# A change to a kernel

A Trainium2 kernel in Tile. Each change is traced through the code before it is run; then its result is given, and at the end why.

## The inputs

From the reference program:

~~~python
D_MODEL = 1024
BATCH = 1
SEQ = 512
DEPTH = 2
N_EVEN = (DEPTH + 1) // 2
N_ODD = DEPTH // 2
M_WIDTH = D_MODEL // 2
M_HEADS = 4
M_HEAD_DIM = M_WIDTH // M_HEADS
M_CONV = 4
QKV_BLOCK = 4
M_CHUNK = 64
S_WIDTH = D_MODEL // 2
S_GROUP = 16
S_GROUPS = S_WIDTH // S_GROUP
S_STATE = 64
DT_MIN = 1e-3
DT_MAX = 1e-1
IN_EVEN = 2 * M_WIDTH + S_WIDTH
MIX_EVEN = M_WIDTH + S_WIDTH
H_EXPAND = 128
H_HEADS = D_MODEL // H_EXPAND
H_WIDTH = H_HEADS * H_EXPAND
H_CHUNK = 64
IN_ODD = 4 * H_WIDTH
D_FF = -(-8 * D_MODEL // (3 * 256)) * 256
EPS = 1e-6
kernel_name = 'hybrid_mlstm_s5_hgrn2_trunk'
~~~

The reference program's inputs, by name, type and shape:

~~~text
x: float32 [1, 512, 1024]
norm_g: float32 [2, 4, 1024]
ab_w_in: float32 [1, 1024, 1536]
ab_conv_w: float32 [1, 4, 512]
ab_conv_b: float32 [1, 512]
ab_wq: float32 [1, 128, 4, 4]
ab_wk: float32 [1, 128, 4, 4]
ab_wv: float32 [1, 128, 4, 4]
ab_w_if: float32 [1, 1536, 8]
ab_b_if: float32 [1, 8]
ab_mh_gain: float32 [1, 512]
ab_skip: float32 [1, 512]
ab_a_re: float32 [1, 32, 64]
ab_a_im: float32 [1, 32, 64]
ab_log_dt: float32 [1, 32]
ab_b_re: float32 [1, 32, 64, 16]
ab_b_im: float32 [1, 32, 64, 16]
ab_c_re: float32 [1, 32, 16, 64]
ab_c_im: float32 [1, 32, 16, 64]
ab_d: float32 [1, 512]
ab_w_glu: float32 [1, 512, 512]
ab_b_glu: float32 [1, 512]
ab_w_out: float32 [1, 1024, 1024]
c_w_in: float32 [1, 1024, 4096]
c_lb_raw: float32 [2, 1024]
c_g_gain: float32 [1, 1024]
c_w_out: float32 [1, 1024, 1024]
ffn_w1: float32 [2, 1024, 2816]
ffn_w3: float32 [2, 1024, 2816]
ffn_w2: float32 [2, 2816, 1024]
~~~

## The kernel

This version passes the check below. Parts that the changes do not touch are left out, as marked.

~~~python
from contextlib import ExitStack
import numpy as np
import concourse.bacc as bacc
import concourse.bass as bass
import concourse.tile as tile
from concourse import mybir
from concourse.bass_utils import run_bass_kernel_spmd
F32 = mybir.dt.float32
F32R = mybir.dt.float32r
BF16 = mybir.dt.bfloat16
AF = mybir.ActivationFunctionType
ALU = mybir.AluOpType
PSUM = bass.MemoryType.PSUM
T = 512
D = 1024
KD = 8
# ... lines 17 to 28 left out
BANKS = {"mm": 4, "s": 2, "m": 2}
def table(**k):
    r, o = {}, 0
    for n, w in k.items():
        r[n] = (o, w)
        o += w
# ... lines 35 to 41 stand in the diff
        self.fr = dict(pe=0.0, v=0.0, a=0.0, g=0.0, d=0.0)
        self.tasks = []
        self.ev = {}
        self.n = 0
        self.table = None
        self.w = 0.0
        self.alone = False
    def spawn(self, gen, wake=0.0, prio=1):
        self.n += 1
        self.tasks.append([wake, prio, self.n, gen, None, None, 0.0])
    SLACK = 1.8
    def on(self, eng, t=0.0):
        return ["v" if eng == "tt" and self.alone else eng.replace("tt", "g"), t]
    def signal(self, key, t):
        self.ev[key] = t
    def run(self):
        while self.tasks:
            now = self.fr["pe"]
# ... lines 60 to 91 left out
    def _go(self, eng, after, cost):
        s = max(self.fr[eng], after, self.w)
        if eng == "v" and cost < 0.15 and after == 0.0:
            cost += 0.06
        self.fr[eng] = s + cost
        self.done = s + cost + self.LAT[eng]
        return self.done
# ... lines 99 to 102 left out
            n *= s
        return n
    def mm(self, out, lhsT, rhs, start=True, stop=True, after=0.0, beside=False):
# ... lines 106 to 112 stand in the diff
    def act(self, out, in_, func=AF.Copy, scale=1.0, bias=0.0, after=0.0):
        x = (0 if isinstance(scale, float) else 0.093) + (0 if isinstance(bias, float) else 0.093)
        t = self.SETS.get(func, self.table)
        if t != self.table:
            self.table = t
            self.nc.scalar.preload_act_table_set(t)
            self.fr["a"] = max(self.fr["a"], self.w) + 1.29
        self.nc.scalar.activation(out=out, in_=in_, func=func, scale=scale, bias=bias)
        return self._go("a", after, self._n(out) / 1200.0 + 0.08 + x)
    def tt(self, out, in0, in1, op, after=0.0, eng="v"):
        n = self._n(out)
        if eng == "v" or self.alone and op != ALU.pow:
            self.nc.vector.tensor_tensor(out=out, in0=in0, in1=in1, op=op)
            return self._go("v", after, n / 960.0 + 0.07)
        self.nc.gpsimd.tensor_tensor(out=out, in0=in0, in1=in1, op=op)
        return self._go("g", after, n * (0.00176 if op == ALU.mult and len(in0.shape) > 2 else 0.0022) + (0.2 + 0.17 * n if op == ALU.pow else 0.1))
    def ts(self, out, in0, s1, op0, s2=None, op1=ALU.bypass, after=0.0, eng="v"):
        n = self._n(out)
        e = self.nc.vector if eng == "v" else self.nc.gpsimd
        e.tensor_scalar(out=out, in0=in0, scalar1=s1, scalar2=s2, op0=op0, op1=op1)
        return self._go(eng, after, n / 1530.0 + (0.065 if isinstance(s1, float) else 0.12) if eng == "v" else n * 0.00096 + 0.1)
    def stt(self, out, in0, scalar, in1, op0, op1, after=0.0):
        self.nc.vector.scalar_tensor_tensor(out=out, in0=in0, scalar=scalar, in1=in1, op0=op0, op1=op1)
        return self._go("v", after, self._n(out) / 960.0 + 0.13)
    def scan(self, out, d0, d1, op0, op1, after=0.0):
        self.nc.vector.tensor_tensor_scan(out, d0, d1, 0.0, op0, op1)
        return self._go("v", after, self._n(out) / 480.0 + 0.07)
    def zero(self, out, value=0.0):
        self.nc.gpsimd.memset(out, value)
        return self._go("g", 0.0, self._n(out) * 0.0009 + 0.05)
    def dma(self, out, in_, after=0.0, mb=0.0):
# ... lines 144 to 146 left out
class Weights:
# ... lines 148 to 151 left out
        self.S, self.pool, self.chunks = S, pool, chunks
# ... lines 153 to 155 left out
    def load(self, i, after=0.0):
# ... lines 157 to 161 left out
        ts = []
# ... lines 163 to 168 left out
    def task(self):
        S = self.S
        ring = []
        for i in range(len(self.chunks)):
# ... lines 173 to 191 left out
            r, n, ts = self.raw.pop(i)
# ... lines 193 to 213 left out
class Kernel:
    def __init__(self, ctx, tc, a, out):
        self.ctx, self.tc, self.nc, self.a, self.out = ctx, tc, tc.nc, a, out
        self.S = Sched(tc.nc)
        self.cst = ctx.enter_context(tc.tile_pool(name="cst", bufs=1))
        self.per = ctx.enter_context(tc.tile_pool(name="per", bufs=1))
        self.wp = ctx.enter_context(tc.tile_pool(name="wp", bufs=1))
        self.ps = ctx.enter_context(tc.tile_pool(name="ps", bufs=4, space=PSUM))
        self.nbank = dict.fromkeys(BANKS, 0)
        self.X = self.per.tile([128, KD, 516], F32, name="X")
# ... lines 224 to 238 left out
    def alloc(self, tag):
        return (yield from self.allocs(tag, 1))[0]
    def allocs(self, tag, count):
        n0 = self.nbank[tag]
        self.nbank[tag] += count
        r = []
        for n in range(n0, n0 + count):
            if n >= BANKS[tag]:
                yield ("free", tag, n - BANKS[tag])
            r.append((self.ps.tile([128, 512], F32, name=f"b{tag}{n}", tag=tag, bufs=BANKS[tag]), ("free", tag, n)))
        return r
    def free(self, key):
        self.S.signal(key, self.S.done)
# ... lines 252 to 260 left out
    def pt(self, tag, shape=(128, 512), dt=F32, bufs=1):
        return self.per.tile(list(shape), dt, name=tag, tag=tag, bufs=bufs)
    def consts(self):
        S, nc, c = self.S, self.nc, self.cst
        p1 = c.tile([128, P1["n"]], F32, name="p1")
        p2 = c.tile([128, P2["n"]], F32, name="p2")
# ... lines 267 to 270 left out
        self.p2 = lambda n: get(p2, P2, n)
        self.ng = self.p1("ng").rearrange("p (l i k) -> p l i k", l=2, i=4)
        self.sel = self.p1("sel")
        self.ident, self.tri = self.p2("ident"), self.p2("tri")
# ... lines 275 to 296 left out
        S.spawn(late(), prio=0)
        S.nc.scalar.preload_act_table_set(S.SETS[AF.Sin])
        S.table = S.SETS[AF.Sin]
        self.mean = c.tile([128, 1], F32, name="mean")
        self.one = c.tile([128, 1], F32, name="one")
# ... lines 302 to 304 left out
        ps = self.ps.tile([128, 512], F32, name="warm", tag="m", bufs=BANKS["m"])
# ... lines 306 to 310 left out
    def rstd_cols(self, accs, nt, after=0.0):
        S = self.S
# ... lines 313 to 329 left out
    def rstd_rows(self, q, nt, tag, strided=False, after=0.0):
        S = self.S
        yield "p2"
        yield after
        ps, key = yield from self.alloc("m")
# ... lines 335 to 347 left out
    def prod(self, ps, chunk, xh, xl, ks, cols, first=True, last=True, kofs=0):
        S = self.S
# ... lines 350 to 361 left out
        S = self.S
        i = self.W.take()
        yield ("w", i)
        ps, key = yield from self.alloc("mm")
# ... lines 366 to 374 left out
        S.spawn(self.evac(evac(ps, slice(0, T), t), key), wake=t, prio=1.3)
    def start4(self, evacs, ready):
        S = self.S
# ... lines 378 to 382 left out
        for hf in range(2):
# ... lines 384 to 397 left out
    def out_phase(self, xh, xl, nk, src, dst, gi=None, nxt=None, need=None, k0=0):
        S = self.S
# ... lines 400 to 412 left out
        def ev(ps, cols, t, m):
# ... lines 414 to 416 left out
            hf = cols.start // 256
# ... lines 418 to 427 left out
            elif not alone:
                sq = self.pt(f"n{2 + m % 2}")
                t = S.act(sq[:, cols], self.y[m][:, cols], AF.Square, after=t)
                t = S.tt(acc[:, cols], acc[:, cols], sq[:, cols], ALU.add, after=t, eng="v" if m >= KD - 2 else "g")
            else:
                sq = self.rj if m == KD - 1 else self.pt("n4")
# ... lines 434 to 445 left out
        ids = [self.W.take() for _ in range(m0, KD)]
        for hf in range(2):
            cols = slice(256 * hf, 256 * hf + 256)
            for j, i in enumerate(ids):
                yield ("w", i)
                ps, key = yield from self.alloc("mm")
                for t in self.prod(ps[:, 0:256], i, xh, xl, range(k0, k0 + nk), cols, kofs=k0):
                    yield 0
                S.spawn(self.evac(ev(ps[:, 0:256], cols, t, m0 + j), key), wake=t)
                if hf == 1:
                    self.W.release(i)
    def junction(self, accs, cols, gi, nxt):
        S = self.S
        hf = cols.start // 256
        l, i = gi
        q, t = yield from self.rstd_cols([a[:, cols] for a in accs], 2, after=S.cur[0])
        rb, t = yield from self.rstd_rows(q, 2, self.rj[:, cols] if nxt or not hf else None, after=t)
        if nxt and hf == 0:
# ... lines 464 to 470 stand in the diff
            yield from self.finish(rb, cols, t)
            S.signal(("half", gi), t)
            return
        tk, low = [0.0] * KD, [None] * KD
        for k in range(KD + 2):
            yield t
            if k < KD:
                if hf == 0:
# ... lines 479 to 481 left out
                tk[k] = S.stt(tmp, self.y[k][:, cols], self.ng[:, l, i, k:k + 1], rb, ALU.mult, ALU.mult, after=t)
            if 0 < k <= KD:
                j = k - 1
                xk = self.x[j][:, cols]
                tmp = self.jt[j % 4 // 2][:, 256 * (j % 2):256 * (j % 2) + 256]
                tk[j] = S.tt(xk, xk, tmp, ALU.add, after=tk[j])
                low[j] = self.operand(j, cols, nxt, tk[j])
            if k > 1:
# ... lines 490 to 497 stand in the diff
            tk = []
            for j in (k, k + 1):
                yield t
                xk, tmp = self.x[j][:, cols], self.fin[j][:, cols]
                tk.append((xk, tmp, S.tt(tmp, self.y[j][:, cols], rb, ALU.mult, after=t)))
            for (xk, tmp, t1), eng in zip(tk, "gg" if k == 2 else "gv"):
                t1 = S.tt(xk, xk, tmp, ALU.add, after=t1, eng=eng)
            S.dma(self.out[:, k:k + 2, cols], self.X[:, k:k + 2, cols], after=max(S.fr["g"], t1), mb=0.26)
            t = max(t, S.fr["v"] - 0.6)
    def operand(self, k, cols, nxt, tk):
        S = self.S
        xk = self.x[k][:, cols]
# ... lines 510 to 528 stand in the diff
        self.xl = [None] * KD
        for k in range(KD):
            yield ("x", k)
            g = self.ng[:, nxt[0], nxt[1], k:k + 1]
            h = self.xh[k] = self.pt(f"xh{k}", dt=F32R)
            l = self.xl[k] = self.pt(f"xl{k}", dt=F32R)
            t = S.act(h, self.x[k], scale=g, after=self.tx[k])
            yield t
            t = S.stt(l, self.x[k], g, h.bitcast(F32), ALU.mult, ALU.subtract, after=t)
            S.signal((nxt, k, 1), t)
            S.spawn(self.square(k, nxt), prio=1.05)
    def square(self, k, nxt):
        S = self.S
        if k == 0:
            self.sums = yield from self.alloc("m")
        else:
            yield ("sq", k - 1)
        sq = self.Y[:, k]
# ... lines 547 to 554 left out
    def prenorm(self, nxt):
        S = self.S
        st = nxt == (0, 0)
        q, t = yield from self.rstd_cols(None if st else [self.acc2], 4, after=S.cur[0])
        self.rc = q
        S.signal(("rc", nxt), t)
        rb, t = yield from self.rstd_rows(q, 4, "n4", strided=st, after=t)
        self.rb = rb
        S.signal(("rb", nxt), t)
    def ffn(self, l, nxt):
        S = self.S
        me = (l, 2)
        with_pool = self.tc.tile_pool(name=f"ffn{l}", bufs=1)
        fp = with_pool.__enter__()
# ... lines 569 to 611 left out
    def lower_bound(self):
        S, c = self.S, self.cst
# ... lines 614 to 617 left out
        self.lb = c.tile([128, 8], F32, name="lb")
        self.oml = c.tile([128, 8], F32, name="oml")
        self.gg = self.p2("gg")
# ... lines 621 to 629 left out
    def mixer1(self, nxt):
        S = self.S
        me = (1, 0)
        pool = self.tc.tile_pool(name="mix1", bufs=1)
        fp = pool.__enter__()
# ... lines 635 to 702 left out
        def gates():
            for h in range(8):
# ... lines 705 to 715 left out
                tk = S.ts(a, a, -1.0, ALU.mult, 1.0, ALU.add, after=t, eng="g")
# ... lines 717 to 743 left out
        def head(h, em, d, b, dec, t4, t6):
# ... lines 745 to 751 left out
            pk, keyk = yield from self.alloc("s")
            for i in range(4):
                c = slice(128 * i, 128 * i + 128)
                tk = S.tp(pk[:, c], em[:, c], self.ident)
# ... lines 756 to 763 left out
            tk = S.act(kst, pk, after=tk)
# ... lines 765 to 787 left out
            for i in range(4):
# ... lines 789 to 795 left out
                to = S.mm(o[64:128], b[:, 128 * i + 64:128 * i + 128], st[:, 2 * i], start=False, stop=True,
                          beside=True)
            yield S.on("a", to)
            sq = self.pt("n6")
# ... lines 800 to 822 left out
        S.spawn(gates(), prio=1)
        S.spawn(heads(), prio=1)
# ... lines 825 to 852 left out
        yield from self.out_phase(oh, ol, KD, None, None, (1, 1), nxt, need=[("out1", h) for h in range(8)])
        pool.__exit__(None, None, None)
    def angle(self, r, th, k):
        S = self.S
# ... lines 857 to 861 left out
    def sincos(self, sn, cs, r, k, outs=None):
        S = self.S
        S.ts(r, r, 6.28, ALU.min, -6.28, ALU.max)
        t = S.act(k, r, AF.Sin, scale=0.5, after=S.fr["v"])
        t = S.act(sn, r, AF.Sin, scale=0.25, after=t)
# ... lines 867 to 869 left out
        S.ts(sn, sn, 2.0, ALU.mult, 2.0, ALU.add)
        for so, co, e in outs or [(sn, cs, None)]:
            c = (slice(None),) * 2 + (e,) if outs else slice(None)
            S.ts(co, cs[c], 1.0, ALU.add)
            S.tt(so, sn[c], k[c], ALU.mult)
    def s5_setup(self, fp):
        S, nc = self.S, self.nc
        w = lambda n, sh: fp.tile(list(sh), F32, name=n)
        tmp = [fp.tile([128, 512], F32, name=f"set{i}", tag=f"t{i}") for i in (2, 3, 4)]
        par = self.p1("s5").rearrange("p (i g) -> p i g", i=3)
        bri = self.setb[:, 0:512].rearrange("p (r g e) -> p r g e", r=2, g=16)
# ... lines 881 to 890 stand in the diff
        dt, th, mag, r, k, sn, cs, ar, ai, x1, x2, gr, gi, rho = [sm[:, i, :] for i in range(14)]
        are, aim = par[:, 0], par[:, 1]
        nc.vector.memset(k, float(np.float32(np.e)))
        def exp(o, x):
            t = S.tt(o, k, x, ALU.pow, after=max(td, S.fr["v"]), eng="g")
            S.ts(x2, x, float(1.0 - np.float32(np.e) / np.e), ALU.mult, 1.0, ALU.add)
# ... lines 897 to 910 stand in the diff
        yield from exp(mag, x1)
        yield S.on("v")
# ... lines 913 to 923 left out
        S.ts(x1, ar, -1.0, ALU.add)
# ... lines 925 to 928 left out
        yield S.on("v")
        S.tt(gi, gi, x1, ALU.subtract)
# ... lines 931 to 937 stand in the diff
        self.angle(r, th, k)
        yield S.on("v")
        S.ts(k, r, 12288.0, ALU.add)
        S.ts(k, k, 12288.0, ALU.subtract)
        S.tt(x1, r, k, ALU.subtract)
        ei = self.sel[:, 32:56].unsqueeze(1).broadcast_to([128, 16, 24])
        b24 = lambda z: z.unsqueeze(2).broadcast_to([128, 16, 24])
        yield S.on("v")
        S.tt(q24, b24(k), ei, ALU.mult)
        S.ts(k24, q24, 1.0 / TWO_PI, ALU.mult, MAGIC, ALU.add)
        yield S.on("v")
        S.ts(k24, k24, MAGIC, ALU.subtract)
# ... lines 950 to 957 left out
        for z, e in ((self.ra, slice(0, 8)), (self.rbb, slice(8, 24))):
            S.ts(z, r24[:, :, e], PI, ALU.min, -PI, ALU.max)
# ... lines 960 to 965 stand in the diff
                          for i in range(4)]
        g1 = gr.unsqueeze(2).broadcast_to([128, 16, 16])
        g2 = gi.unsqueeze(2).broadcast_to([128, 16, 16])
        S.tt(A1, g1, bri[:, 0], ALU.mult)
        S.tt(B1, g2, bri[:, 1], ALU.mult)
        yield S.on("v")
# ... lines 972 to 979 stand in the diff
        for e in range(1, 4):
            p, q = pc[:, :, :, (e - 1) // 2], pc[:, :, :, e // 2]
# ... lines 982 to 986 left out
            S.tt(pc[:, 0, :, e], x1, x2, ALU.subtract)
            t = S.tt(pc[:, 1, :, e], cs, dt, ALU.add)
            S.act(pb[:, :, :, 3 - e], pc[:, :, :, e - 1], after=t)
        S.tt(rho, mag, mag, ALU.mult)
# ... lines 991 to 1102 stand in the diff
            yield ("u", s)
        self.yh, self.yl = [None] * 4, [None] * 4
        U = self.U = [self.X[:, 4 + j, 0:T] for j in range(4)]
        for j in range(4):
            u = self.X[:, j, 0:T]
            ps, key = yield from self.alloc("s")
            for p in range(4):
                c = slice(128 * p, 128 * p + 128)
                t = S.tp(ps[:, c], u[:, c], self.ident)
            yield t
            S.act(U[j], ps, after=t)
            self.free(key)
        S.signal("ud", S.fr["pe"])
        v3 = lambda x: x.rearrange("p (g c) -> p g c", g=4)
        for j in range(4):
            yield ("WB", j)
            yield ("cs", j)
            t1, t2, t3, t4 = [fp.tile([128, T], F32, name=f"t{i}", tag=f"t{i}") for i in range(1, 5)]
            co, si = self.cs[j]
            pv = yield from self.allocs("s", 2)
# ... lines 1123 to 1129 stand in the diff
            S.tt(t1, vr, co, ALU.mult, after=t)
            yield S.on("v")
            S.tt(t4, vr, si, ALU.mult)
            self.free(kr)
            yield S.on("v")
            S.tt(t3, vi, co, ALU.mult)
# ... lines 1136 to 1143 stand in the diff
                S.zero(v3(z)[:, :, 0:1])
            yield S.on("v")
            S.tt(t1, t1, t2, ALU.add)
            yield S.on("v")
            rho = lambda p: self.rho[:, 4 * j + p:4 * j + p + 1].broadcast_to([128, 128])
            for p in range(4):
                c = slice(128 * p, 128 * p + 128)
# ... lines 1151 to 1153 left out
            for p in range(4):
                c = slice(128 * p, 128 * p + 128)
# ... lines 1156 to 1170 left out
    def rotations(self, fp):
        S = self.S
        v4 = lambda x: x.rearrange("p (g a b) -> p g a b", g=4, a=8)
        yield ("rc", (0, 0))
        for j in range(4):
            cs = fp.tile([128, 2, T], F32, name="csq", tag="S6", bufs=2) if j < 2 else self.Y[:, 2 * j:2 * j + 2]
            k = fp.tile([128, T], F32, name="tp", tag="tp")
            co, si = cs[:, 0], cs[:, 1]
            g4 = slice(4 * j, 4 * j + 4)
            yield S.on("v")
            t = S.tt(v4(si), self.ra[:, g4].unsqueeze(3).broadcast_to([128, 4, 8, 16]),
                     self.rbb[:, g4].unsqueeze(2).broadcast_to([128, 4, 8, 16]), ALU.add)
            yield S.on("a", t)
            S.act(k, si, AF.Sin, scale=-0.5, after=t)
            t = S.act(co, si, AF.Sin, scale=0.25, after=t)
            yield S.on("a", t)
            t = S.act(si, co, AF.Square, scale=2.0)
            S.act(co, k, AF.Square)
            yield S.on("v", t)
            t = S.stt(si, si, 2.0, k, ALU.subtract, ALU.mult, after=t)
            yield S.on("a")
            t = max(t, S.act(co, co, AF.Identity, scale=-2.0, bias=self.one))
            self.cs[j] = co, si
            S.signal(("cs", j), t)
            yield t
    def s5_out(self, fp, j, xr, xi):
# ... lines 1197 to 1218 stand in the diff
        self.free(key)
        self.yh[j] = fp.tile([128, T], F32R, name=f"yh{j}", tag=f"S1{j}")
        self.yl[j] = fp.tile([128, T], F32R, name=f"yl{j}", tag=f"S2{j}")
        t1_ = S.act(self.yh[j], U[j], after=t)
        yield S.on("v", t1_)
        t = S.tt(self.yl[j], U[j], self.yh[j].bitcast(F32), ALU.subtract, after=t1_)
        S.signal(("yl", j), t)
    def ml_setup(self, fp):
        S, nc = self.S, self.nc
        wq = self.p2("wqkv").rearrange("p (i j e) -> p i j e", i=3, j=4)
        wt = self.p2("wqkt").rearrange("p (i j e) -> p i j e", i=2, j=4)
        self.cv = self.p2("conv").rearrange("p (j i) -> p j i", j=4)
        self.hv = self.p2("hv").rearrange("p (i j) -> p i j", i=3)
        self.bif = self.p2("bif")
        self.wg = self.tts[:, 1536:1792].rearrange("p (z j g) -> p z j g", z=2, j=4)
        self.negm = fp.tile([128, 128], BF16, name="negm")
        self.idb = fp.tile([128, 128], BF16, name="idb")
        yield ("rc", (0, 0))
# ... lines 1237 to 1266 left out
        ps, key = yield from self.alloc("m")
# ... lines 1268 to 1274 left out
    def conv(self, j, t):
        S = self.S
# ... lines 1277 to 1279 left out
        yield S.act(y, x, AF.Identity, scale=w(3), bias=w(4), after=t)
# ... lines 1281 to 1287 left out
    def mlstm(self, fp):
        S, nc = self.S, self.nc
# ... lines 1290 to 1328 left out
        S.spawn(values(), prio=0.8)
        S.spawn(queries(), prio=1.15)
# ... lines 1331 to 1353 left out
        S.act(b, lf, AF.Abs, after=t)
# ... lines 1355 to 1357 left out
        S.stt(lf, lf, 0.0, b, ALU.min, ALU.subtract, after=t)
# ... lines 1359 to 1379 left out
        one = lambda h: self.sel[:, 62 + h:63 + h].broadcast_to([128, 128])
        P = [None] * 4
        def head(h):
# ... lines 1383 to 1385 left out
            pd, kd = yield from self.alloc("mm")
# ... lines 1387 to 1393 left out
            self.free(kd)
            ps, key = yield from self.alloc("m")
# ... lines 1396 to 1399 left out
            self.free(key)
            S.signal(("P", h), t)
        S.spawn(head(0), prio=1.2)
        S.spawn(head(1), prio=1.2)
        yield t
        ps, key = yield from self.alloc("m")
        for i in range(4):
# ... lines 1407 to 1413 stand in the diff
        tg = S.act(gate, ps[:, 0:384].rearrange("p (i z h) -> p i z h", i=4, z=3)[:, :, :, 0:4], after=t)
        tg = S.act(sold_, ps[:, 384:400], after=t)
        self.free(key)
        sold = lambda h, c: sold_[:, 4 * h + c:4 * h + c + 1]
        kw = []
        for i in range(4):
            if i == 2:
                for h in (2, 3):
                    yield ("P", h - 2)
                    S.spawn(head(h), prio=1.2)
            ps, key = yield from self.alloc("m")
            for h in range(4):
                t = S.tp(ps[:, tok[h]], xc[:, h, tok[i]], self.ident)
            yield S.on("v", max(t, tg))
            k_ = self.pt(f"xh{4 + i}")
            kw.append(k_)
            S.tt(k_.rearrange("p (h e) -> p h e", h=4), ps.rearrange("p (h e) -> p h e", h=4),
                 gate[:, i, 0].unsqueeze(2).broadcast_to([128, 4, 128]), ALU.mult, after=max(t, tg))
# ... lines 1432 to 1438 left out
        for i in range(4):
# ... lines 1440 to 1442 left out
            nxt = tc_[:]
# ... lines 1444 to 1468 left out
        S, nc = self.S, self.nc
# ... lines 1470 to 1509 left out
        ps, key = yield from self.alloc("mm")
# ... lines 1511 to 1538 left out
        S = self.S
# ... lines 1540 to 1545 left out
    def mixer0(self, nxt):
        S, nc = self.S, self.nc
        me = (0, 0)
        pool = self.tc.tile_pool(name="mix0", bufs=1)
        fp = pool.__enter__()
        self.setb = fp.tile([128, 1536], F32, name="setb")
        self.xc = fp.tile([128, 4, T], F32, name="xc")
        self.tts = fp.tile([128, 2048], F32, name="tts", tag="kT")
        for tag in ("S6", "S6", "tp", "t1", "t2", "t3", "t4", "e1", "e1") + tuple(
# ... lines 1555 to 1557 left out
        S.spawn(self.startup(me), prio=0)
        S.spawn(self.W.task(), prio=0.5)
        S.spawn(self.s5_setup(fp), prio=1.05)
        S.spawn(self.ml_setup(fp), prio=0.85)
        S.spawn(self.s5_main(fp), prio=1)
        S.spawn(self.mlstm(fp), prio=1.05)
        S.spawn(self.skip(), prio=1.1)
# ... lines 1565 to 1574 stand in the diff
        for j in range(4):
            i = self.W.take()
            for kk in range(2):
                yield ("w", i, kk if i == 0 else 0)
                wh, wl, tw = self.W.t[i]
                k = 2 * j + kk
                yield (me, k, 1)
                xs = [x[k].rearrange("p (c s) -> p s c", s=4) for x in (self.xh, self.xl)]
                for s in range(4):
                    ps, key = bs[s]
                    S.mm(ps, xs[0][:, s], wh[:, 512 * kk:512 * kk + 512], start=k == 0, stop=False, after=tw)
                    S.mm(ps, xs[0][:, s], wl[:, 512 * kk:512 * kk + 512], start=False, stop=False)
                    t = S.mm(ps, xs[1][:, s], wh[:, 512 * kk:512 * kk + 512], start=False, stop=k == KD - 1)
                    if k == KD - 1:
                        S.spawn(self.evac(evu(s, ps, t), key), wake=t, prio=0.6)
# ... lines 1590 to 1612 left out
        for j in range(4):
            yield from self.full(self.xh, self.xl, KD, evm(j))
            self.W.bias = 3.0
        for j in range(4):
# ... lines 1617 to 1622 stand in the diff
                    yield ("os", m - 2)
                sg = fp.tile([128, T], F32, name="sg", tag=f"t{1 + m % 2}")
                t = S.act(sg, ps, AF.Sigmoid, bias=self.hv[:, 2, m:m + 1], after=t)
                yield "read"
# ... lines 1627 to 1634 stand in the diff
                S.signal(("os", m), t)
            return f
        for g in range(2):
            i = self.W.take()
            yield ("w", i)
            for mm in range(2):
                for k in range(4):
                    yield ("yl", k)
                ps, key = yield from self.alloc("mm")
                for k in range(4):
                    for t in self.prod(ps, i, self.yh, self.yl, [k], slice(0, T), first=k == 0, last=k == 3,
                                       kofs=-4 * mm):
                        yield 0
                S.spawn(self.evac(evo(2 * g + mm)(ps, None, t), key), wake=t, prio=1)
# ... lines 1649 to 1662 left out
        yield from self.out_phase(osh, osl, 4, None, part, need=[("os", k) for k in range(4)])
        for i in range(4):
            yield ("om", i)
        S.spawn(tail(), prio=0)
# ... lines 1667 to 1669 left out
def chunks(I):
# ... lines 1671 to 1693 left out
    at = dict(q=0, f=8, g=24)
# ... lines 1695 to 1697 left out
    L += [mt(I["c_w_out"][0], 0, 8, m) for m in range(8)]
    L += ffn(1)
    return L
def layout(I):
    f = np.float32
    L = chunks(I)
    W = np.zeros((len(L), 128, 1024), f)
    for i, c in enumerate(L):
        W[i, :, :c.shape[1]] = c
    p = np.arange(128)
    pair = lambda z: z.reshape((16, 2 * 64) + z.shape[2:]).swapaxes(0, 1)
    ft = lambda z, n: z.reshape(n, 128).T
    sel = np.zeros((128, 66), f)
    sel[:, 0:32] = p[:, None] // 4 == np.arange(32)[None]
    sel[:, 32:40] = 16 * np.arange(8)
    sel[:, 40:56] = np.arange(16)
# ... lines 1714 to 1721 stand in the diff
    gsel = (p[:, None] % 32 == np.r_[0:4, [-1] * 28, 4:8][None]).astype(f)
    v1 = dict(ng=I["norm_g"].reshape(2, 4, 8, 128).transpose(3, 0, 1, 2),
              s5=np.stack([pair(I["ab_a_re"][0]), pair(I["ab_a_im"][0]),
                           pair(np.repeat(I["ab_log_dt"][0][:, None], 64, 1))], 1),
              sel=sel)
    v2 = dict(ident=np.eye(128, dtype=f), tri=tri, gsel=gsel,
              conv=np.concatenate([I["ab_conv_w"][0], I["ab_conv_b"]], 0).reshape(5, 4, 128).transpose(2, 1, 0),
# ... lines 1729 to 1735 stand in the diff
        "W": W,
        "p1": join(P1, v1),
        "p2": join(P2, v2),
        "s5bc": np.concatenate([pair(I[n][0]).reshape(128, -1) for n in ("ab_b_re", "ab_b_im")] +
                               [pair(I[n][0].swapaxes(1, 2)).reshape(128, -1) for n in ("ab_c_re", "ab_c_im")], 1),
        "wif": np.repeat(I["ab_w_if"][0].reshape(3, 4, 32, 1, 4, 8), 4, 3).transpose(2, 3, 0, 1, 4, 5)
        .reshape(128, 384),
    }
    return {k: np.ascontiguousarray(v) for k, v in a.items()}, [c.shape[1] for c in L]
def build(tc, a, out, widths):
    with ExitStack() as ctx:
        K = Kernel(ctx, tc, a, out.rearrange("k p t -> p k t"))
        S = K.S
        with tc.manual_schedule():
            K.W = Weights(S, K.wp, [a["W"][j, :, :n] for j, n in enumerate(widths)])
# ... lines 1751 to 1760 left out
def kernel(**inputs):
    I = {k: np.asarray(v) for k, v in inputs.items()}
# ... lines 1763 to 1771 left out
~~~

## The check

Each version is built for the chip and then run in the instruction-level simulator with its race detector on. The run must end, and the outputs must be finite and agree with the reference within bounds. A version can fail by a data race, a semaphore race, a deadlock, NaN or inf, wrong values, a read of memory that it has not written, or a refusal by the build. The simulator fills memory that was never written with NaN and refuses most reads of bytes that still belong to an earlier tile. Tile gives a tile its slot at its first write; tiles of one tag take their slots in the order in which the code first writes them, while other ready work may be reordered; a deadlock over slots is found when the kernel is built. The race detector takes semaphore waits and drains, with what follows from them, as order. Queue order serves between TensorE's matmuls and transposes, except in the row-tile case below; on another engine it does not order a compute instruction's write after an earlier compute instruction's read, whatever the distance. It also counts as data races, when nothing orders them, two engines on one PSUM bank and 32-partition quadrant, reads included; two matmuls from different row tiles of one tiling mode into one bank and quadrant; and two Pool instructions in which different Q7 cores both read or both write the same 16 partitions, the cores being counted from each operand's start partition. A wait on an engine's compute instruction covers its earlier compute instructions. Most reads of SBUF or PSUM bytes last written under another tensor's name are refused, padding included.

## Change 1, to the kernel above

~~~diff
--- before.py
+++ after.py
@@ -35,7 +35,7 @@
     r["n"] = o
     return r
 P1 = table(ng=64, s5=48, sel=66)
-P2 = table(ident=128, tri=128, gsel=36, conv=20, wqkv=48, wqkt=32, hv=12, lb=16, gg=8, dd=16, bif=1)
+P2 = table(ident=128, tri=128, gsel=36, conv=20, wqkv=48, wqkt=32, hv=12, lb=16, gg=8, dd=8, dm=16, bif=1)
 class Sched:
     def __init__(self, nc):
         self.nc = nc
@@ -106,7 +106,7 @@
         p = 4 if lhsT.dtype == F32 else 1
         n = 12 if beside else max(self._n(out), 32 * p)
         self.nc.tensor.matmul(out, lhsT=lhsT, rhs=rhs, start=start, stop=stop, skip_group_check=True)
-        return self._go("pe", after, p * n / 2400.0 + 0.003)
+        return self._go("pe", after, p * n / 2400.0 + 0.003 if lhsT.dtype != F32R else n * 0.000428 + 0.0085)
     def tp(self, out, in_, ident, after=0.0):
         self.nc.tensor.transpose(out, in_, ident)
         return self._go("pe", after, 0.107)
@@ -464,7 +464,7 @@
             self.jt = self.pt("n6"), self.pt("n4")
             self.xh = [None] * KD
             self.xl = [None] * KD
-            self.acc2 = self.pt("n1")
+            S.spawn(self.sums_of(nxt), prio=2)
         if hf:
             yield ("half", gi)
         if nxt is None:
@@ -490,8 +490,6 @@
                 low[k - 2]()
             t = max(t, S.fr["v"] - 0.6)
         S.signal(("half", gi), t)
-        if hf == 1:
-            S.spawn(self.prenorm(nxt), wake=max(S.fr["g"], S.fr["v"], self.tsq))
     def finish(self, rb, cols, t):
         S = self.S
         for k in range(0, KD, 2):
@@ -510,19 +508,22 @@
         h, l = self.xh[k][:, cols], self.xl[k][:, cols]
         g = self.ng[:, nxt[0], nxt[1], k:k + 1]
         t1 = S.act(h, xk, scale=g, after=tk)
-        if k == 0:
-            S.act(self.acc2[:, cols], xk, AF.Square, after=tk)
-        else:
-            sq = self.pt(f"n{2 + k % 2}")
-            self.tsq = S.act(sq[:, cols], xk, AF.Square, after=tk)
-            if k < KD - 1 or not cols.start:
-                S.tt(self.acc2[:, cols], self.acc2[:, cols], sq[:, cols], ALU.add, after=self.tsq)
+        ts = S.act(self.y[k][:, cols], xk, AF.Square, after=tk)
+        if cols.start:
+            S.signal((nxt, "sq", k), ts)
         def low():
             t2 = S.stt(l, xk, g, h.bitcast(F32), ALU.mult, ALU.subtract, after=t1)
-            if k == KD - 1 and cols.start:
-                self.tsq = S.tt(self.acc2[:, cols], self.acc2[:, cols], sq[:, cols], ALU.add, after=self.tsq)
             S.signal((nxt, k, cols.start // 256), t2)
         return low
+    def sums_of(self, nxt):
+        S = self.S
+        yield (nxt, "sq", 0)
+        self.acc2 = self.pt("n1")
+        for k in range(1, KD):
+            yield (nxt, "sq", k)
+            yield S.on("v")
+            t = S.tt(self.acc2, self.y[0] if k == 1 else self.acc2, self.y[k], ALU.add)
+        S.spawn(self.prenorm(nxt), wake=t)
     def startup(self, nxt):
         S = self.S
         self.xh = [None] * KD
@@ -881,10 +882,10 @@
         cri = self.setb[:, 768:1280].rearrange("p (r g e) -> p r g e", r=2, g=16)
         pb = self.setb[:, 1280:1408].rearrange("p (r g s) -> p r g s", r=2, g=16)
         pc = self.setb[:, 1408:1536].rearrange("p (r g s) -> p r g s", r=2, g=16)
-        self.WC = [[fp.tile([128, 4, 128], F32, name=f"WC{i}{q}", tag=f"S{3 + i}{q}") for q in range(4)]
-                   for i in range(2)]
-        m1 = self.WC
-        self.TT = fp.tile([128, 16, 128], F32, name="TT", tag="S5")
+        M = [fp.tile([128, 16, 4, 16], F32, name=f"M{i}", tag=f"S4{i}") for i in range(2)]
+        self.WC = [[fp.tile([128, 8, 4, 2, 16], F32, name=f"WC0{z}", tag=f"S3{z}") for z in range(2)]]
+        self.TT = fp.tile([128, 16, 4, 2, 16], F32, name="TT", tag="S5")
+        self.kkp = self.tts[:, 0:896].rearrange("p (g u s e) -> p g u s e", g=4, u=2, s=7)
         td = self.t1
         yield td
         sm = w("s5sm", (128, 14, 16))
@@ -897,14 +898,17 @@
             yield t
             S.tt(o, o, x2, ALU.mult, after=t)
         def zeros():
-            for q in range(4):
-                for i in range(2):
-                    yield S.on("g")
-                    S.zero(self.WC[i][q])
-                S.signal(("z", q), S.fr["g"])
-            yield S.on("g")
-            S.zero(self.TT)
+            for z in self.WC[0] + [self.TT, self.kkp[:, :, :, 4:7]]:
+                yield S.on("g")
+                S.zero(z)
             S.signal("tz", S.fr["g"])
+        def zeros1():
+            yield "m1"
+            self.WC.append([fp.tile([128, 8, 4, 2, 16], F32, name=f"WC1{z}", tag=f"S4{z}") for z in range(2)])
+            for z in self.WC[1]:
+                yield S.on("g")
+                S.zero(z)
+            S.signal("tz1", S.fr["g"])
         yield from exp(dt, par[:, 2])
         S.tt(x1, are, dt, ALU.mult)
         S.tt(th, aim, dt, ALU.mult)
@@ -931,7 +935,7 @@
         S.tt(gr, gr, cs, ALU.add)
         S.tt(gi, gi, x2, ALU.mult)
         S.tt(gr, gr, x2, ALU.mult)
-        self.ra = self.tts[:, 1792:1920].rearrange("p (g e) -> p g e", g=16)
+        self.ra = self.tts[:, 1168:1296].rearrange("p (g e) -> p g e", g=16)
         self.rbb = self.setb[:, 512:768].rearrange("p (g e) -> p g e", g=16)
         q24, k24, r24 = [z[:, 0:384].rearrange("p (g e) -> p g e", g=16) for z in tmp]
         S.ts(th, r, 4.0, ALU.mult)
@@ -960,6 +964,7 @@
         self.cs = {}
         S.spawn(self.rotations(fp), wake=S.fr["v"], prio=1)
         S.spawn(zeros(), prio=0.6)
+        S.spawn(zeros1(), prio=0.6)
         yield "setb"
         yield S.on("v")
         A1, B1, A2, B2 = [tmp[i // 2][:, 256 * (i % 2):256 * (i % 2) + 256].rearrange("p (g e) -> p g e", g=16)
@@ -972,8 +977,8 @@
         S.tt(A2, g1, bri[:, 1], ALU.mult)
         S.tt(B2, g2, bri[:, 0], ALU.mult)
         yield S.on("v")
-        S.tt(bri[:, 0], A1, B1, ALU.subtract)
-        S.tt(bri[:, 1], A2, B2, ALU.add)
+        S.tt(M[0][:, :, 3], A1, B1, ALU.subtract)
+        S.tt(M[1][:, :, 3], A2, B2, ALU.add)
         yield S.on("v")
         S.ts(pc[:, 0, :, 0], ar, 0.0, ALU.add)
         S.ts(pc[:, 1, :, 0], ai, 0.0, ALU.add)
@@ -991,112 +996,107 @@
         S.tt(rho, rho, rho, ALU.mult)
         self.rho = rho
         yield max(S.fr["v"], S.fr["a"] + 0.2)
-        oab = [self.pt("n5"), self.pt("n0"), self.tts[:, 1024:1536]]
-        def outer(w, z, ns, p, ip, m, im, op):
+        oab = [self.pt("n5"), self.pt("n0"), self.setb[:, 0:512]]
+        def outer(dst, z, ns, p, ip, m, im, op):
             g = slice(8 * z, 8 * z + 8)
             pp = lambda i: p[:, i, g, 0:ns].unsqueeze(3).broadcast_to([128, 8, ns, 16])
-            mm = lambda i: m[:, i, g].unsqueeze(2).broadcast_to([128, 8, ns, 16])
+            mm = lambda i: m[i][:, g].unsqueeze(2).broadcast_to([128, 8, ns, 16])
             nonlocal no
-            A4, B4 = [o[:, 0:128 * ns].rearrange("p (g s e) -> p g s e", g=8, s=ns) for o in (oab[1 + no], oab[0])]
             no = 1 - no
+            v = [o[:, 0:128 * ns].rearrange("p (g s e) -> p g s e", g=8, s=ns) for o in oab]
+            B4, A4 = (v[no], dst[:, g, 0:ns]) if ns == 3 else (v[0], v[1 + no])
+            yield S.on("v")
             S.tt(B4, pp(ip[1]), mm(im[1]), ALU.mult)
             yield S.on("v")
             S.tt(A4, pp(ip[0]), mm(im[0]), ALU.mult)
             yield S.on("v")
             t = S.tt(A4, A4, B4, op)
-            for y in range(2):
-                d = w[2 * z + y].rearrange("p g (s u e) -> p g s u e", s=4, u=2)
-                yield S.on("a", t)
+            if ns == 4:
                 for u in range(2):
                     h = slice(64 * u, 64 * u + 64)
-                    t = S.act(d[h, :, 0:ns, u, :], A4[h, 4 * y:4 * y + 4], after=t)
+                    yield S.on("a", t)
+                    t = S.act(dst[z][h, :, :, u, :], A4[h], after=t)
             return t
         no = nt = 0
-        kk, kx, nci = self.tts[:, 0:512], self.tts[:, 512:1024], self.tts[:, 512:768]
-        kd = self.tts[:, 1024:1536].rearrange("p (g u q) -> p g u q", g=16, u=2)
-        ci = [cri[:, 0].rearrange("p g e -> p (g e)"), nci]
-        S.ts(nci, cri[:, 1].rearrange("p g e -> p (g e)"), -1.0, ALU.mult)
-        self.WB = [[None] * 4, [None] * 4]
+        nci = self.tts[:, 896:1168]
+        ci = [self.setb[:, 768:1040], nci]
+        S.zero(nci[:, 256:272])
+        S.ts(nci[:, 0:256], self.setb[:, 1024:1280], -1.0, ALU.mult)
+        self.WB = [None] * 4
+        two = [slice(64 * u, 64 * u + 64) for u in range(2)]
         def turn(q, t):
             yield "p2"
+            wb = self.WB[q] = fp.tile([128, 2, 4, 64], F32, name=f"WB{q}", tag=f"S1{q}")
+            ps, key = yield from self.alloc("s")
             for i in range(2):
-                wb = fp.tile([128, 4, 128], F32, name=f"WB{i}{q}", tag=f"S{1 + i}{q}")
-                self.WB[i][q] = wb
-                ps, key = yield from self.alloc("s")
                 for p in range(4):
-                    tp = S.tp(ps[:, 128 * p:128 * p + 128], m1[i][q][:, p, :], self.ident, after=t)
-                yield tp
-                S.act(wb, ps.rearrange("p (g x) -> p g x", x=128), after=tp)
-                self.free(key)
+                    for h in two:
+                        tp = S.mm(ps[h, 256 * i + 64 * p:256 * i + 64 * p + 64],
+                                  M[i][h, 4 * q + p].rearrange("p s e -> p (s e)"), self.ident[h, h], after=t,
+                                  beside=h.start > 0)
+            yield tp
+            S.act(wb, ps.rearrange("p (i g x) -> p i g x", i=2, x=64), after=tp)
+            self.free(key)
             S.signal(("WB", q), S.fr["a"] + 0.2)
             ps, key = yield from self.alloc("s")
-            for p in range(4):
-                c = slice(64 * q + 32 * (p // 2), 64 * q + 32 * (p // 2) + 32)
-                o = ps[32 * p:32 * p + 32, 0:128]
-                S.mm(o, ci[0][:, c], m1[0][q][:, p, :], start=True, stop=False, beside=p > 0)
-                tp = S.mm(o, ci[1][:, c], m1[1][q][:, p, :], start=False, stop=True, beside=p > 0)
+            for u, h in enumerate(two):
+                for i in range(2):
+                    for p in range(4):
+                        g = 4 * q + p
+                        tp = S.mm(ps[32 * p:32 * p + 32, 64 * u:64 * u + 64], ci[i][h, 16 * g:16 * g + 32],
+                                  M[i][h, g].rearrange("p s e -> p (s e)"), start=i == 0, stop=i == 1, beside=p > 0)
             nonlocal nt
             nt += 1
             if nt == 4:
                 S.signal("m1", tp)
             yield tp
-            t = S.act(kk[:, 128 * q:128 * q + 128], ps[:, 0:128], after=tp)
+            t = S.act(self.kkp[:, q, :, 0:4], ps[:, 0:128].rearrange("p (u s e) -> p u s e", u=2, s=4), after=tp)
             self.free(key)
             S.signal(("kk", q), t)
+        bb = [M[i][:, :, 3] for i in range(2)]
         for z in range(2):
-            yield ("z", 2 * z + 1)
-            for i in range(2):
-                for q in (2 * z, 2 * z + 1):
-                    d = m1[i][q].rearrange("p g (s u e) -> p g s u e", s=4, u=2)
-                    for u in range(2):
-                        h = slice(64 * u, 64 * u + 64)
-                        S.act(d[h, :, 3, u, :], bri[h, i, 4 * q:4 * q + 4])
-            yield from outer(m1[0], z, 3, pb, (0, 1), bri, (0, 1), ALU.subtract)
-            t = yield from outer(m1[1], z, 3, pb, (0, 1), bri, (1, 0), ALU.add)
+            yield from outer(M[0], z, 3, pb, (0, 1), bb, (0, 1), ALU.subtract)
+            t = yield from outer(M[1], z, 3, pb, (0, 1), bb, (1, 0), ALU.add)
             for q in (2 * z, 2 * z + 1):
                 S.spawn(turn(q, t), wake=t, prio=2)
-            yield S.on("v")
         yield "m1"
         S.cur[1] = 0.95
-        S.spawn(self.toeplitz(kk, kx, kd), prio=0.9)
-        oab[2] = self.setb[:, 0:512]
+        S.spawn(self.toeplitz(), prio=0.9)
+        yield "tz"
+        cr = [cri[:, i] for i in range(2)]
         for z in range(2):
-            yield S.on("v")
-            yield from outer(self.WC[0], z, 4, pc, (0, 1), cri, (0, 1), ALU.subtract)
+            yield from outer(self.WC[0], z, 4, pc, (0, 1), cr, (0, 1), ALU.subtract)
+        yield S.on("v")
         S.ts(pc, pc, -1.0, ALU.mult)
+        yield "tz1"
         for z in range(2):
-            yield S.on("v")
-            t = yield from outer(self.WC[1], z, 4, pc, (0, 1), cri, (1, 0), ALU.add)
-            for q in (2 * z, 2 * z + 1):
-                S.signal(("WC", q), t)
-    def toeplitz(self, kk, kx, kd):
+            t = yield from outer(self.WC[1], z, 4, pc, (0, 1), cr, (1, 0), ALU.add)
+            S.signal(("WC", z), t)
+    def toeplitz(self):
         S = self.S
         for q in range(4):
             yield ("kk", q)
-        ps, key = yield from self.alloc("s")
-        for g in range(4):
-            c = slice(128 * g, 128 * g + 128)
-            t = S.tp(ps[:, c], kk[:, c], self.ident)
-        yield t
-        k4 = kd.rearrange("p (a b) u q -> p a b u q", b=2)
-        for b in range(2):
-            src = ps.rearrange("p (a z) -> p a z", z=64)[:, :, 48 * b:48 * b + 16]
-            t = S.tt(k4[:, :, b], src.unsqueeze(2).broadcast_to([128, 8, 2, 16]),
-                     self.sel[:, 56:58].unsqueeze(1).unsqueeze(3).broadcast_to([128, 8, 2, 16]), ALU.mult, after=t)
-        self.free(key)
-        kf = kd.rearrange("p g u q -> p g (u q)")
-        kx = kx.rearrange("p (g x) -> p g x", g=16)
-        q = slice(96, 128)
-        S.tt(kx[q], self.ident[q, 96:128].unsqueeze(1).broadcast_to([32, 16, 32]),
-             self.p2("dd")[q].unsqueeze(2).broadcast_to([32, 16, 32]), ALU.mult)
-        t = S.tt(kf[q], kf[q], kx[q], ALU.add)
         yield "tz"
+        dk = self.tts[:, 1296:1424].rearrange("p (g u e) -> p g u e", g=4, u=2)
+        yield S.on("v")
+        S.tt(dk, self.p2("dd").rearrange("p (g u) -> p g u", u=2).unsqueeze(3).broadcast_to([128, 4, 2, 16]),
+             self.p2("dm").unsqueeze(1).unsqueeze(1).broadcast_to([128, 4, 2, 16]), ALU.mult)
+        k3 = self.kkp[:, :, :, 3]
+        t = S.tt(k3, k3, dk, ALU.add)
         for t_ in range(4):
-            for s in range(t_ + 1):
-                src = 32 * (s + 3 - t_)
-                yield S.on("a", t)
-                S.act(self.TT[32 * s:32 * s + 32, :, 32 * t_:32 * t_ + 32], kf[src:src + 32], after=t)
-        S.signal("TT", S.fr["a"])
+            ps, key = yield from self.alloc("s")
+            for q in range(4):
+                for u in range(2):
+                    tp = S.mm(ps[64 * u:64 * u + 64, 128 * q:128 * q + 128],
+                              self.kkp[:, q, u, 3 - t_:7 - t_].rearrange("p s e -> p (s e)"), self.ident, after=t,
+                              beside=u > 0)
+            yield tp
+            for u in range(2):
+                h = slice(64 * u, 64 * u + 64)
+                yield S.on("a", tp)
+                ta = S.act(self.TT[h, :, t_, u], ps.rearrange("p (g q) -> p g q", q=32)[h, :, 0:16], after=tp)
+            self.free(key)
+        S.signal("TT", ta)
     def s5_main(self, fp):
         S = self.S
         for s in range(4):
@@ -1123,7 +1123,9 @@
             for i in range(2):
                 for p in range(4):
                     c = slice(128 * p, 128 * p + 128)
-                    t = S.mm(pv[i][0][:, c], self.WB[i][j][:, p, :], U[j][:, c])
+                    for u in range(2):
+                        h = slice(64 * u, 64 * u + 64)
+                        t = S.mm(pv[i][0][h, c], self.WB[j][h, i, p], U[j][h, c], beside=u > 0)
             yield t
             (vr, kr), (vi, ki) = pv
             yield S.on("v", t)
@@ -1136,8 +1138,8 @@
             yield S.on("v")
             t = S.tt(t2, vi, si, ALU.mult)
             self.free(ki)
-            xr = fp.tile([128, T], F32, name=f"xr{j}", tag=f"S1{j}")
-            xi = fp.tile([128, T], F32, name=f"xi{j}", tag=f"S2{j}")
+            xr = fp.tile([128, T], F32, name=f"xr{j}", tag=f"S2{j}")
+            xi = fp.tile([128, T], F32, name=f"xi{j}", tag=f"S1{j}")
             yield S.on("tt", t)
             tb_ = S.tt(t3, t3, t4, ALU.subtract, after=t, eng="g")
             for z in (xr, xi):
@@ -1197,22 +1199,15 @@
         S = self.S
         U = self.U
         yield "TT"
-        yield ("WC", j)
+        yield ("WC", j // 2)
         ps, key = yield from self.alloc("mm")
-        for p in range(4):
-            c = slice(128 * p, 128 * p + 128)
-            S.mm(ps[:, c], U[j][:, c], self.TT[:, 4 * j + p, :], start=True, stop=False)
-            S.mm(ps[:, c], xr[:, c], self.WC[0][j][:, p, :], start=False, stop=False)
-            t = S.mm(ps[:, c], xi[:, c], self.WC[1][j][:, p, :], start=False, stop=True)
-        yield S.on("a", t)
-        t = S.act(U[j].rearrange("p (t g q) -> p g t q", t=4, g=4), ps.rearrange("p (g t q) -> p g t q", g=4, t=4),
-                  after=t)
-        self.free(key)
-        yield t
-        ps, key = yield from self.alloc("mm")
-        for i in range(4):
-            c = slice(128 * i, 128 * i + 128)
-            t = S.tp(ps[:, c], U[j][:, c], self.ident)
+        for t_ in range(4):
+            o = slice(128 * t_, 128 * t_ + 128)
+            for n, (w, x) in enumerate(((self.TT[:, 4 * j:4 * j + 4], U[j]), (self.WC[0][j // 2][:, 4 * (j % 2):], xr),
+                                        (self.WC[1][j // 2][:, 4 * (j % 2):], xi))):
+                for p in range(4):
+                    t = S.mm(ps[32 * p:32 * p + 32, o], w[:, p, t_].rearrange("p u q -> p (u q)"),
+                             x[:, 128 * p:128 * p + 128], start=n == 0, stop=n == 2, beside=p > 0)
         yield S.on("a", t)
         t = S.act(U[j].rearrange("p (c t) -> p t c", t=4), ps.rearrange("p (t c) -> p t c", t=4),
                   AF.Gelu_apprx_tanh, after=t)
@@ -1407,7 +1402,7 @@
             t = S.tp(ps[:, 96 * i:96 * i + 68], K2[0:68, tok[i]], self.ident[0:68, 0:68])
         for h in range(4):
             t = S.mm(ps[:, 384 + 4 * h:388 + 4 * h], one(h), c3(K2)[:, :, 127])
-        yield ("WC", 3)
+        yield ("WC", 1)
         gate = self.setb[:, 1280:1328].rearrange("p (i z h) -> p i z h", i=4, z=3)
         sold_ = self.setb[:, 1328:1344]
         yield t
@@ -1565,10 +1560,8 @@
         def evu(s, ps, t):
             yield ("rc", me)
             yield S.on("a")
-            for j in range(4):
-                u = self.X[:, j, 0:T].rearrange("p (g s e) -> p g s e", g=4, s=4)
-                t = S.act(u[:, :, s, :], ps[:, 128 * j:128 * j + 128].rearrange("p (g e) -> p g e", g=4),
-                          scale=self.rc[:, s:s + 1], after=t)
+            u = self.X[:, 0:4, 0:T].rearrange("p j (g s e) -> p j g s e", g=8, s=4)[:, :, :, s]
+            t = S.act(u, ps.rearrange("p (j g e) -> p j g e", j=4, g=8), scale=self.rc[:, s:s + 1], after=t)
             S.signal(("u", s), t)
         bs = yield from self.allocs("s", 2)
         bs += yield from self.allocs("mm", 2)
@@ -1617,6 +1610,7 @@
             yield from self.full(self.xh, self.xl, KD, evz(j))
         S.signal("zmd", S.fr["pe"])
         osh, osl = [None] * 4, [None] * 4
+        os2 = {}
         def evo(m):
             def f(ps, cols, t):
                 if m > 1:
@@ -1627,8 +1621,10 @@
                 yield S.on("v", t)
                 t = S.tt(sg, sg, self.X[:, 4 + m, 0:T], ALU.mult, after=t)
                 yield S.on("a", t)
-                osh[m] = fp.tile([128, T], F32R, name=f"osh{m}", tag=f"S3{m}")
-                osl[m] = fp.tile([128, T], F32R, name=f"osl{m}", tag=f"S4{m}")
+                if m % 2 == 0:
+                    os2[m // 2] = [fp.tile([128, 2, T], F32R, name=f"{n}{m // 2}", tag=f"{tag}{m // 2}")
+                                   for n, tag in (("osh", "S3"), ("osl", "S4"))]
+                osh[m], osl[m] = [z[:, m % 2] for z in os2[m // 2]]
                 t1 = S.act(osh[m], sg, after=t)
                 yield S.on("v", t1)
                 t = S.tt(osl[m], sg, osh[m].bitcast(F32), ALU.subtract, after=t1)
@@ -1714,8 +1710,10 @@
     sel[:, 56:58] = (p[:, None] // 16) % 2 == np.arange(2)[None]
     sel[0:64, 58:62] = p[0:64, None] % 32 == np.arange(4)[None]
     sel[64:, 62:66] = np.arange(64)[:, None] == np.arange(4)[None]
-    dd = np.zeros((128, 16), f)
-    dd[96:] = I["ab_d"][0].reshape(16, 32).T
+    dd = np.zeros((4, 32, 4, 2), f)
+    dd[:, 0:16] = I["ab_d"][0].reshape(4, 4, 2, 16).transpose(1, 3, 0, 2)
+    dd = dd.reshape(128, 8)
+    dm = (p[:, None] % 32 == np.arange(16)[None]).astype(f)
     bif = np.zeros((128, 1), f)
     bif[0:4, 0], bif[32:36, 0] = I["ab_b_if"][0].reshape(2, 4)
     tri = (p[:, None] <= p[None]).astype(f)
@@ -1729,7 +1727,7 @@
               wqkv=np.stack([I[n][0].reshape(4, 128, 4).swapaxes(0, 1) for n in ("ab_wq", "ab_wk", "ab_wv")], 1),
               wqkt=np.stack([I[n][0].swapaxes(1, 2).reshape(4, 128, 4).swapaxes(0, 1) for n in ("ab_wq", "ab_wk")], 1),
               hv=np.stack([ft(I["ab_mh_gain"][0], 4), ft(I["ab_skip"][0], 4), ft(I["ab_b_glu"][0], 4)], 1),
-              lb=I["c_lb_raw"].reshape(2, 8, 128).transpose(2, 0, 1), gg=ft(I["c_g_gain"][0], 8), dd=dd, bif=bif)
+              lb=I["c_lb_raw"].reshape(2, 8, 128).transpose(2, 0, 1), gg=ft(I["c_g_gain"][0], 8), dd=dd, dm=dm, bif=bif)
     join = lambda tab, v: np.concatenate([v[n].reshape(128, -1) for n in tab if n != "n"], 1)
     a = {
         "x": I["x"][0].T.reshape(8, 128, T),
~~~

### Trace

1. Hunks, in the diff's order.
- `P2`: `dd` shrinks to 8 columns, `dm` (16) is added.
- `mm`: cost model for F32R only.
- `junction`/`operand`/`sums_of`: squares go into `self.y[k][:, cols]`; `acc2` (tag `n1`) is summed in a new task, which spawns `prenorm`.
- `s5_setup`: new `M[i]` [128,16,4,16] on tags `S40`, `S41`; `WC[0]` on `S30`, `S31`; `WC[1]` later on `S40`, `S41`; `TT` [128,16,4,2,16]; `kkp` = `tts[:, 0:896]`.
- `zeros`/`zeros1`; `ra` moves to `tts[:, 1168:1296]`; `M[i][:, :, 3]` is written in place of `bri`.
- `outer`, `nci` = `tts[:, 896:1168]`, `turn` (64-partition matmuls into "s" banks), `toeplitz`.
- `s5_main`: `pv` matmuls split in halves; `xr`, `xi` swap tags `S1j`, `S2j`.
- `s5_out`: 32-partition outputs into one "mm" bank.
- `mlstm` waits on `("WC", 1)`; `evu` becomes one activation; `osh`/`osl` become pairs; `layout` builds `dd`, `dm`.

2. `sums_of`. Are the squares written over `y[k]` after its last read? In `junction`, trip k issues the `stt` reading `y[k][:, cols]`; `operand(j = k - 1)` is traced one trip after the read of `y[j]`, so the tracked read precedes the write. The signal `(nxt, "sq", k)` fires only when `cols.start` is 256. Half 1 first waits on `("half", gi)`, so both halves of `y[k]` hold squares by then. Trip k=1 writes `acc2 = y[0] + y[1]` whole, and trips 2 to 7 accumulate, which leaves no unwritten column.

3. `tts` columns: `kkp` 0:896 (4·2·7·16 = 896), `nci` 896:1168, `ra` 1168:1296, `dk` 1296:1424, `wg` 1536:1792. The ranges are disjoint. `kkp[..., 4:7]` is zeroed by `zeros`, `0:4` by the activation in `turn`; `toeplitz` waits on all four `("kk", q)` and on `"tz"`.

4. The 32-wide windows `ci[i][h, 16g:16g+32]`. For g=15 they span 240:272. In `nci` columns 256:272 are set by `S.zero(nci[:, 256:272])`. In `ci[0]` = `setb[:, 768:1040]` they are `setb` 1008:1040, inside `cri` (768:1280). The load of `setb` is left out. The extra 16 output partitions are discarded later by `[h, :, 0:16]`.

5. `outer` with ns=3. `A4` = `dst[:, g, 0:3]` of `M`, inputs `bb` = `M[i][:, :, 3]`, written earlier by the two `tt` lines: disjoint slices of s. `no` alternates 1, 0, so `B4` alternates `n0`, `n5`, 384 columns of 512. With ns=4, `v[2]` = `setb[:, 0:512]` overwrites `bri` only after `yield "m1"`, and `bri` was last read for `A1..B2`.

6. First matmul block of `turn`. Operands `M[i][h, ...]` and `self.ident[h, h]` start at partition 0 or 64, with K=64 and 64 output partitions `ps[h, ...]`. For h=0:64 the tile is row 0, column 0, writing quadrants 0 and 1. For h=64:128 it is row 64, column 64, writing quadrants 2 and 3. The Trainium skill, "TensorE: Matmul & The Clock Gate", takes the row tile from the operands' start partition and the column tile from the output's. Different row tiles share the bank here but never a quadrant. Each matmul has start and stop set, so no sum is cut short. Columns run from 0:64 (i=0, p=0) to 448:512 (i=1, p=3).

7. Second matmul block of `turn`:
`S.mm(ps[32 * p:32 * p + 32, 64 * u:64 * u + 64], ci[i][h, 16 * g:16 * g + 32], M[i][h, g]..., start=i == 0, stop=i == 1)`.
Loop order is u, i, p, all into the one tile `ps` of [128, 512] F32, which is 2 KiB per partition, one bank. For q=0:
- u=0, i=0, p=0..3: operands on partitions 0:64, outputs on partitions 0:32, 32:64, 64:96, 96:128, columns 0:64, start set.
- u=0, i=1: same places, accumulating.
- u=1, i=0, p=0: operands on partitions 64:128, output on partitions 0:32, columns 64:128.
- last, u=1, i=1, p=3: operands on 64:128, output on 96:128, columns 64:128.

The written-bits first: each quadrant p holds one group at a time, and the u=0 group is finished before the u=1 start clears the bank's bits in that quadrant. Data stays, so the values would be right.

8. The row tiles. Do u=0 and u=1 meet in one bank and quadrant? Every matmul has the same shape, K=64 by 32 output partitions, so the tiling mode is the same. u=0 uses row tile 0 and u=1 row tile 64, and both write quadrant p of the same bank for every p. What orders them? Between the two trips of u there is no `yield`, no new `alloc`, and no instruction of another engine touching `ps`; the activation into `kkp` comes after both. `beside` changes only the cost estimate in `mm`. A wait on input data orders a matmul after the VectorE producer, not after the earlier matmul, and both halves of `M[i]` and `nci` come from the same 128-partition instructions. Tile gives two TensorE instructions queue order only. The Trainium skill, "PSUM — Partial Sum Buffer", states that different row tiles may not access one bank at the same time, that software has to synchronise them, and that a different address in the same bank and quadrant still collides. The check counts this pair as a data race, and queue order is excluded across row tiles. The removed code used full 128-partition operands here, a single row tile.

9. `toeplitz`. `lhsT` = `kkp[:, q, u, 3-t_:7-t_]` spans all 128 partitions and 64 contiguous columns; t_=0 reads s=3:7, t_=3 reads s=0:4. Output `ps[64u:64u+64, 128q:128q+128]` differs by column tile only, on row tile 0 throughout.

10. `pv` in `s5_main`. `WB[j][h, i, p]`, `U[j][h, c]` and `pv[i][0][h, c]` all use the same half h, so row tile 64 writes only quadrants 2 and 3, as in step 6.

11. `s5_out`. K=128, `lhsT` 32 columns, output quadrant p, columns `128 t_`. Per quadrant, n=0 starts and n=2 stops before t_+1 starts: one open group at a time. `w[:, p, t_]` with j=3 indexes `WC[..][1][:, 4 + p]`, at most 7 of 8.

12. Slots. `WC[1]` takes `S40`, `S41` after `"m1"`, signalled after the last matmul reading `M`. `xi` takes `S1j` after the `pv` matmuls have read `WB[j]`. `S30`, `S31`, `S40`, `S41` grow to 4 KiB while `S32`, `S33`, `S42`, `S43` have no printed user, so the sum stays level; the tag list at lines 1555 to 1557 is left out. `evu` writes a 4-dimensional pattern [128, 4, 8, 16], which fits the 4-D operand layout.

13. Weighing. Steps 2 to 6 and 9 to 12 show no build refusal, slot cycle or unwritten read in the printed lines. Step 8 shows a pair of matmuls from row tiles 0 and 64 into one bank and quadrant with only queue order between them. It does not depend on timing and arises in the first `turn` that runs, during `s5_setup`, before any output is formed. The run is expected to stop there with a data race on the "s" bank.

Verdict before the run: it fails with a data race (chance of passing: 12 in 100).

### Result

The version failed with a data race.

~~~text
PsumBankConflict: PSUM bank conflict (core 0): PE WRITE(bs4_564) and the earlier PE WRITE(bs4_564) both use PSUM bank 2, partitions 0-31, and nothing orders them: the earlier instruction is PE instruction #175 and engine PE is only synchronized with PE instructions through #154. PSUM collision: two Tensor Engine matmuls from different row tiles (stationary operands at SBUF partitions 0 and 64, tiling mode 64x32) write the same PSUM bank quadrant (partitions 0-31 and 0-31) without ordering. The PE array runs different row tiles of one tiling mode concurrently; on trn2 this is NRT error 1004 (PSUM_COLLISION) at 4 or more fp32 columns per matmul and silently wrong sums at 1-2 columns.
Prior Instruction I-569 :  PE Matmult out=[dt.float32@bs4_564_set:[[512, 32], [1, 64]]] in=[dt.float32@M1_166_set:[[1024, 64], [1, 64]], dt.float32@tts_105_set+896:[[2048, 64], [1, 32]]] start_tensor_calc=False stop_tensor_calc=True tile_size=(64, 32) tile_position=(0, 0) 
Current Instruction I-573 :  PE Matmult out=[dt.float32@bs4_564_set+64:[[512, 32], [1, 64]]] in=[dt.float32@M0_165_set+65536:[[1024, 64], [1, 64]], dt.float32@setb_103_set+99072:[[1536, 64], [1, 32]]] start_tensor_calc=True stop_tensor_calc=False tile_size=(64, 32) tile_position=(64, 0) 
~~~

## Trying a fix

Step 8 found this fault. I-569 is the i=1 matmul of the u=0 trip, on row tile 0, and I-573 the i=0 matmul of the u=1 trip, on row tile 64. Both write partitions 0-31 of bank 2. Each u needs its own bank.

~~~diff
--- before.py
+++ after.py
@@ -1039,10 +1039,10 @@
             self.free(key)
             S.signal(("WB", q), S.fr["a"] + 0.2)
-            ps, key = yield from self.alloc("s")
+            pu = yield from self.allocs("s", 2)
             for u, h in enumerate(two):
                 for i in range(2):
                     for p in range(4):
                         g = 4 * q + p
-                        tp = S.mm(ps[32 * p:32 * p + 32, 64 * u:64 * u + 64], ci[i][h, 16 * g:16 * g + 32],
+                        tp = S.mm(pu[u][0][32 * p:32 * p + 32, 0:64], ci[i][h, 16 * g:16 * g + 32],
                                   M[i][h, g].rearrange("p s e -> p (s e)"), start=i == 0, stop=i == 1, beside=p > 0)
             nonlocal nt
@@ -1051,6 +1051,7 @@
                 S.signal("m1", tp)
             yield tp
-            t = S.act(self.kkp[:, q, :, 0:4], ps[:, 0:128].rearrange("p (u s e) -> p u s e", u=2, s=4), after=tp)
-            self.free(key)
+            for u, (ps, key) in enumerate(pu):
+                t = S.act(self.kkp[:, q, u, 0:4], ps[:, 0:64].rearrange("p (s e) -> p s e", s=4), after=tp)
+                self.free(key)
             S.signal(("kk", q), t)
         bb = [M[i][:, :, 3] for i in range(2)]
~~~

With one bank per u, each bank sees a single row tile, and its reuse waits for the evacuating activation. The new risk is slots: a turn now holds both "s" banks. Tickets are given in order, the first bank is freed before the pair is requested, and no earlier holder in the printed lines waits on a turn, so a deadlock is unlikely. A later race or wrong value that this stop hid remains possible. Chance of passing: 80 in 100.

The patched version passed the check.

The run confirms a cure: in the second block of `turn` each row tile now owns a bank, and the slots caused no deadlock; it was not run on a chip. "each bank sees a single row tile" holds for that block only, since the first block puts both row tiles in one "s" bank, in different quadrants. "Each u needs its own bank" is too strict: a wait that orders the matmuls of u=1 after those of u=0 would also meet the rule. Given up: other users of "s" wait while a turn holds both banks, and one activation became two.

## Why change 1 failed

The rule that decides the case is in the Trainium skill, "PSUM — Partial Sum Buffer": matmuls from different row tiles of one tiling mode must not write one bank and quadrant unsynchronised. Before the change the full 128-partition operands made one row tile, for which queue order serves.

A chip would likely be harmed (not run): each matmul writes 64 fp32 columns, and error 1004 is stated from 4 up.

The trace in hindsight. Step 8 decided it, on the loop order written out in step 7, and both hold. Step 4 rested on the left-out load of `setb`, and step 12 on the left-out tag list and on "no printed user" for `S32`, `S33`, `S42`, `S43`. The results settle that the build accepts the space, the slots and the 4-dimensional `evu` pattern. The patched version leaves the lines of steps 2 to 6 and 9 to 11 alone, except that it splits the activation into `kkp` of step 3 in two and moves the output of the matmul whose windows step 4 counts. Its pass bears out in the simulator that they raise no further fault, the block of step 6 with two row tiles in one bank but different quadrants included.

To carry over. When a change splits a 128-partition matmul into operands that start at different partitions (here 0 and 64), list for every matmul its row tile, output bank and output quadrant. Two row tiles of one tiling mode need different banks or different quadrants, or a wait or an explicit drain between them; different columns of one PSUM tile do not separate them.
